# A change to a kernel

A Trainium2 kernel in Tile. Each change is traced through the code before it is run; then its result is given, and at the end why.

## The inputs

From the reference program:

~~~python
D_MODEL = 1024
BATCH = 1
SEQ = 256
DEPTH = 1
MIX_WIDTH = D_MODEL
MLA_WIDTH = MIX_WIDTH // 2
RET_WIDTH = MIX_WIDTH - MLA_WIDTH
MLA_HEADS = 4
MLA_NOPE_DIM = 128
MLA_ROPE_DIM = 64
MLA_QK_DIM = MLA_NOPE_DIM + MLA_ROPE_DIM
MLA_V_DIM = MLA_WIDTH // MLA_HEADS
MLA_Q_RANK = 256
MLA_KV_RANK = 128
Q_BLOCK = 128
RET_HEADS = 4
RET_HEAD_DIM = RET_WIDTH // RET_HEADS
RET_CHUNK = 128
MEM_TOKENS = 256
CROSS_HEADS = 4
CROSS_HEAD_DIM = D_MODEL // CROSS_HEADS
N_GROUPS = 4
EXPERTS_PER_GROUP = 8
N_EXPERTS = N_GROUPS * EXPERTS_PER_GROUP
TOP_K = 2
EXPERT_FF = 256
ROPE_BASE = 10000.0
EPS = 1e-6
NEG_INF = -1e30
IN_SPLITS = (MLA_Q_RANK, MLA_KV_RANK, MLA_ROPE_DIM, RET_WIDTH, RET_WIDTH, RET_WIDTH, RET_WIDTH)
IN_COLS = sum(IN_SPLITS)
DEPTH_2 = 2
HEAD_DIM = 64
FOX_HEADS = 8
FOX_WIDTH = FOX_HEADS * HEAD_DIM
POOL_GROUPS = 4
POOL_WINDOWS = (2, 4, 8, 16)
POOL_WIDTH = D_MODEL - FOX_WIDTH
POOL_GROUP_DIM = POOL_WIDTH // POOL_GROUPS
RWKV_HEADS = D_MODEL // HEAD_DIM
def setup_inputs(seed=0):
    out = dict(first_inputs(seed))
    for name, value in second_inputs(seed + 1).items():
        if name != "x":
            out[name + "_2"] = value
    return out
def setup_inputs(seed=0):
    import zlib
    import numpy as np
    out = dict(_drawn_inputs(seed))
    spreads = {}
    factors = {'mla_q_norm_g': 7.082,
     'mla_kv_norm_g': 8.0,
     'mla_q_qk_g': 8.0,
     'mla_k_qk_g': 8.0,
     'ret_gn_g': 13.815,
     'cross_norm_g': 8.0,
     'mem_norm_g': 4.01,
     'cross_q_qk_g': 4.271,
     'cross_k_qk_g': 4.673,
     'hy_f_bias_2': 21.808,
     'hy_q_gain_2': 118.944,
     'hy_k_gain_2': 123.4,
     'rw_k_k_2': 200.0,
     'rw_ln_b_2': 200.0,
     'moe_norm_g': 8.0,
     'router_b_group': 8.0,
     'router_b_expert': 8.0,
     'ffn_norm_2': 3.246,
     'hy_pool_scale_2': 33.063,
     'rw_w0_2': 3.654,
     'rw_w1_2': 8.0,
     'rw_w2_2': 8.0,
     'rw_a0_2': 2.776,
     'rw_a1_2': 3.354,
     'rw_a2_2': 3.321,
     'rw_k_a_2': 20.662,
     'rw_r_k_2': 2.979,
     'rw_ln_w_2': 44.842}
    for name, (base, spread) in spreads.items():
        noise = np.random.default_rng([zlib.crc32(name.encode()), seed]).standard_normal(out[name].shape)
        drawn = base * np.exp(spread * noise) if base else spread * noise
        out[name] = __import__('jax').numpy.asarray(drawn.astype(out[name].dtype))
    for name, factor in factors.items():
        out[name] = (out[name] * factor).astype(out[name].dtype)
    return out
~~~

## The kernel

This version passes the check below. Parts that the changes do not touch are left out, as marked.

~~~python
import math
from contextlib import ExitStack, contextmanager
from itertools import chain
import numpy as np
import concourse.bass as bass
import concourse.tile as tile
from concourse import mybir
F32 = mybir.dt.float32
F32R = mybir.dt.float32r
I32 = mybir.dt.int32
U32 = mybir.dt.uint32
AF = mybir.ActivationFunctionType
# ... lines 13 to 15 left out
P = 128
D = 1024
T = 256
# ... lines 19 to 103 left out
    def __init__(self, b, nk, tag, bufs, pool=None):
# ... lines 105 to 122 left out
class Norm:
    def __init__(self, b, x, gain, pool=None, tag="f"):
        self.b, self.x, self.gain = b, x, gain
        self.f = Feat(b, 8, tag, None if pool else b.nf, pool)
        self.ss = b.small.tile([P, 2, 2], F32, name=b.nm("nss"))
    def half(self, c):
        b = self.b
        for i in range(2 * c, 2 * c + 2):
# ... lines 131 to 134 left out
            for k in range(2):
                f1, f2 = self.f.k(2 * i + k)
                src = ps[:, k * T : (k + 1) * T]
                g = self.gain[:, 2 * i + k : 2 * i + k + 1]
# ... lines 139 to 157 left out
class Block:
    def __init__(self, ctx, tc, I, C, out, dbg=None, phases="ABCDEFG"):
        self.ctx, self.tc, self.nc, self.I, self.C, self.out = ctx, tc, tc.nc, I, C, out
# ... lines 161 to 163 left out
        self.wp = e(tc.tile_pool(name="wp", bufs=1))
# ... lines 165 to 171 left out
        self.held = {}
# ... lines 173 to 196 left out
            with tc.tile_pool(name="pC", bufs=1, reuse_waits="tile") as self.pp:
# ... lines 198 to 229 left out
    def t(self, shape, tag, bufs=1, dt=F32):
        pool = self.small if shape[-1] * (shape[1] if len(shape) > 2 else 1) <= 32 else self.side or self.pp
        return pool.tile(list(shape), dt, tag=tag, bufs=bufs, name=self.nm(tag))
    def s2(self, n, p=P):
        return self.pp.tile([P, 512], F32, tag="s2", bufs=self.n2, name=self.nm("s2"))[:p, :n]
    def s4(self, n, p=P):
        return self.pp.tile([P, 1024], F32, tag="s4", bufs=self.n4, name=self.nm("s4"))[:p, :n]
    def psa(self, w=512):
        return self.pa.tile([P, 512], F32, tag="acc", name=self.nm("acc"))[:, :w]
# ... lines 239 to 261 left out
    def ts(self, out, a, s1, s2=None, op0=ALU.mult, op1=None):
        if op1 is None:
            self.nc.vector.tensor_scalar(out, a, s1, None, op0)
        else:
            self.nc.vector.tensor_scalar(out, a, s1, s2, op0, op1)
# ... lines 267 to 363 left out
        at = 0
# ... lines 365 to 386 left out
    def norm_diag(self, x):
        out = []
        for t in range(2):
# ... lines 390 to 394 left out
            dg = self.t([P, P], "diag", 2)
            self.ts(dg, self.ident, r)
            out.append(dg)
# ... lines 398 to 403 left out
    def spread(self, rs):
        ps = self.psb(T)
        for t in range(2):
            dg = self.t([P, P], "diag", 2)
            self.nc.gpsimd.tensor_tensor(dg, self.ident, rs[t].broadcast_to([P, P]), ALU.mult)
            self.mm(ps[:, t * P : (t + 1) * P], self.ones, dg, True, True)
# ... lines 410 to 412 left out
    def ssq_heads(self, src, H, W):
# ... lines 414 to 418 left out
        sq = self.s2(512).rearrange("p (h w) -> p h w", h=H)
# ... lines 420 to 422 left out
    def rope_tables(self, rx):
# ... lines 424 to 430 left out
        ang = self.s2(2 * n).rearrange("p (t n) -> p t n", t=2)
        for t in range(2):
            self.ts(ang[:, t, :], inv, posf[:, t : t + 1])
        kk = self.s2(2 * n).rearrange("p (t n) -> p t n", t=2)
# ... lines 435 to 455 left out
    def rope(self, out, x, t, half, H, off):
        c = self.cos[:, t, off : off + half].unsqueeze(1).broadcast_to([P, H, half])
        s = self.sin[:, t, off : off + half].unsqueeze(1).broadcast_to([P, H, half])
        m = self.s2(H * 2 * half).rearrange("p (h w) -> p h w", h=H)
# ... lines 460 to 462 left out
        o = self.s2(H * 2 * half).rearrange("p (h w) -> p h w", h=H)
# ... lines 464 to 467 left out
    def softmax(self, ps, n, H, scale, diag=None):
        if diag is None:
            src = ps
        else:
            s = self.s2(H * n).rearrange("p (h n) -> p h n", h=H)
# ... lines 473 to 481 left out
        p = self.s2(H * n).rearrange("p (h n) -> p h n", h=H)
# ... lines 483 to 491 left out
        nc, I = self.nc, self.I
# ... lines 493 to 549 left out
    def junk(self):
        return self.s2(512).bitcast(mybir.dt.bfloat16)
    def lin_res(self, f, w, x, after=None, parts=((0, (0, 1), 0), (1, (0, 1), 1))):
# ... lines 553 to 563 left out
        nc, I = self.nc, self.I
# ... lines 565 to 669 left out
    def units(self, scores, turn, us, n, after=None):
# ... lines 671 to 714 left out
    def head_norm(self, dst, gain, c, todo, he):
        def go(t, ps):
            pv = ps.rearrange("p (h w) -> p h w", h=2)
            r = self.rstd(self.ssq_heads(pv, 2, 256), 1.0 / 256, he()[t])
            def late():
                n = self.t([P, 512], "rr", 4)
                for h in range(2):
                    self.stt(n[:, h * 256 : (h + 1) * 256], pv[:, h, :], r[:, h : h + 1], gain)
# ... lines 723 to 733 left out
        nc, I = self.nc, self.I
# ... lines 735 to 754 left out
        nc, I = self.nc, self.I
# ... lines 756 to 793 left out
    def cross_out(self, o, x, after=None):
# ... lines 795 to 813 left out
    def phase_c(self, x, o):
        nc, I = self.nc, self.I
        self.n2 = 4
        self.ring += [self.pp] * NPC
        ones = self.ones
        strict, iota = (self.pp.tile([P, n], F32, name="c_" + k) for k, n in (("strict", P), ("iota", 68)))
        wr = self.pp.tile([P, 8, 36], F32, name="wr")
        nc.gpsimd.dma_start(wr, I["router"].rearrange("(k p) c -> p k c", p=P))
        bb = self.vec_b(I["rowC"], 36, "rowC")
        for tl, k in ((strict, "strict"), (iota, "iota")):
            nc.gpsimd.dma_start(tl, self.C[k])
        gain = self.col["moe_norm_g"]
        for k in range(8):
            self.ts(wr[:, k, :], wr[:, k, :], gain[:, k : k + 1])
        xT = [self.t([P, 8, P], "xs", 2) for t in range(2)]
        ss = self.t([P, 2, 2], "ssC")
        pl = self.psb(72).rearrange("p (t e) -> p t e", t=2)
        def half(c):
            sl = slice(c * 512, c * 512 + 512)
            for t in range(2):
                ps = self.psb(512)
                for j in range(4):
                    self.tr(ps[:, j * P : (j + 1) * P], x[:, t, (4 * c + j) * P : (4 * c + j + 1) * P])
                pv = ps.rearrange("p (k c) -> p k c", k=4)
                if t:
                    nc.vector.tensor_copy(xT[t][:, 4 * c : 4 * c + 4, :], pv)
                else:
                    ins = nc.scalar.copy(xT[t][:, 4 * c : 4 * c + 4, :], pv)
                for k in range(4 * c, 4 * c + 4):
                    self.mm(pl[:, t, :], xT[t][:, k, :], wr[:, k, :], k == 0 and t == 0, k == 7)
            with self.tc.issue_after(ins.ins):
                for t in range(2):
                    self.act(self.junk()[:, :512], x[:, t, sl], AF.Square, accum_out=ss[:, t, c : c + 1])
        if o is None:
            half(0)
            half(1)
            self.ring += [self.pp] * 8
        else:
            with self.right("pS") as self.sp:
                self.cross_out(o, x, half)
                self.load_experts(NPC)
            self.po_.__exit__(None, None, None)
            p3 = self.right("pX")
            self.ring += [p3.__enter__()] * 8
        self.ring += [self.wp] * 5
        self.load_experts(31 + NPC - self.ahead)
        s2 = self.t([P, 2], "ssD")
        self.tt(s2, ss[:, :, 0], ss[:, :, 1], ALU.add)
        r = self.rstd(s2, 1.0 / D, EPS, self.small.tile([P, 2], F32, name="rC"))
        lg = self.pp.tile([P, 2, 36], F32, name="lg")
        self.tt(lg, pl, r.unsqueeze(2).broadcast_to([P, 2, 36]), ALU.mult)
        route = self.route(lg, bb, iota)
        A = next(route)
        pp = self.psb(64).rearrange("p (t e) -> p t e", t=2)
        self.mm(pp, strict, A, True, False)
        self.mm(pp[:, 1, :], ones, A[:, 0, :], False, True)
        pos = self.pp.tile([P, 2, 32], F32, name="pos")
        self.ts(pos, A, -1e6, 1e6, ALU.mult, ALU.add)
        self.tt(pos, pos, pp, ALU.add)
        def slots(g):
            m = self.t([P, 2, 4, 32], "Pm", 2)
            es = slice(4 * g, 4 * g + 4)
            for t in range(2):
                self.tt(m[:, t], pos[:, t, es].unsqueeze(2).broadcast_to([P, 4, 32]), iota[:, :32].unsqueeze(1).broadcast_to([P, 4, 32]), ALU.is_equal)
                ins = nc.vector.tensor_scalar(m[:, t], m[:, t], r[:, t : t + 1], None, ALU.mult)
            return m, ins.ins
        Pm, ins = slots(0)
        with self.tc.issue_after(ins):
            G = next(route)
            ri = self.t([P, 2], "ri", 1)
            nc.vector.reciprocal(ri, r)
            Gi = self.pp.tile([P, 2, 32], F32, name="Gi")
            self.tt(Gi, G, ri.unsqueeze(2).broadcast_to([P, 2, 32]), ALU.mult)
            over = self.pp.tile([P, 2, 32], F32, name="over")
            self.ts(over, pp, 32.0, op0=ALU.is_ge)
            self.tt(over, over, G, ALU.mult)
        acc = [self.psa(512) for _ in range(4)]
        for g in range(8):
            if g == 4:
                cnt = self.psb(32)
                with self.tc.issue_after(last.ins):
                    for t in range(2):
                        self.mm(cnt, ones, A[:, t, :], t == 0, t == 1)
                mx = self.pp.tile([P, 1], F32, name="mxc")
# ... lines 898 to 906 stand in the diff
                self.tt(PG[:, t], Pm[:, t], Gi[:, t, es].unsqueeze(2).broadcast_to([P, 4, 32]), ALU.mult)
            xs = self.t([P, 8, P], "xs", 2)
            def gather(b):
                ps = self.psb(256)
                for j in range(2):
                    k = 2 * b + j
                    for t in range(2):
                        self.mm(ps[:, j * P : (j + 1) * P], x[:, t, k * P : (k + 1) * P], Pm[:, t].rearrange("p e s -> p (e s)"), t == 0, t == 1)
                gb = gain[:, 2 * b : 2 * b + 2].unsqueeze(2).broadcast_to([P, 2, P])
                return nc.vector.tensor_tensor(xs[:, 2 * b : 2 * b + 2, :], ps.rearrange("p (k c) -> p k c", k=2), gb, ALU.mult)
            def up(k):
                w = self.expert(24 * g + 2 * k)
                for j in range(4):
                    self.mm(gu[32 * j : 32 * j + 32, :], xs[:, k, 32 * j : 32 * j + 32], w[j], k == 0, k == 7)
                self.load_experts(2)
            gather(0)
            gu = self.psb(512)
            for k in range(4):
                up(k)
                if k < 3:
                    got = gather(k + 1)
            pT = self.t([P, T], "pgT", 2)
            ps = self.psb(T)
            for t in range(2):
                self.tr(ps[:, t * P : (t + 1) * P], PG[:, t].rearrange("p e s -> p (e s)"))
            nc.vector.tensor_copy(pT, ps)
            for k in range(4, 8):
                up(k)
            h = self.s2(512)
            self.act(h[:, :256], gu[:, :256], AF.Silu)
            self.tt(h[:, :256], h[:, :256], gu[:, 256:], ALU.mult)
            hT = self.t([P, 2, P], "hT", 2)
            ps = self.psb(256)
# ... lines 940 to 945 stand in the diff
                    w = self.expert(24 * g + 16 + 4 * n + 2 * k)
                    for j in range(4):
                        self.mm(py[32 * j : 32 * j + 32, :], hT[:, k, 32 * j : 32 * j + 32], w[j], k == 0, k == 1)
                    self.load_experts(2)
                y = self.s2(512)
                self.act(y, py)
                for t in range(2):
                    last = self.mm(acc[2 * t + n], pT[:, t * P : (t + 1) * P], y, g == 0, g == 7)
            if g < 7:
                with self.tc.issue_after(got.ins):
                    Pm, _ = slots(g + 1)
        for n in range(2):
            for t in range(2):
                sl = slice(n * 512, (n + 1) * 512)
                self.tt(x[:, t, sl], acc[2 * t + n], x[:, t, sl], ALU.add)
        if o is not None:
            p3.__exit__(None, None, None)
        return x
    def expert(self, i):
        w = [self.we.pop(i), self.we.pop(i + 1)]
        return [w[j // 2][:, j % 2, :] for j in range(4)]
    def overflow(self, x, r, gain, over, acc):
        nc = self.nc
        W = self.I["experts"].rearrange("(g n h) p c -> g n h p c", n=12, h=2)
# ... lines 970 to 976 stand in the diff
                for j in range(4):
                    self.mm(ps[:, j * P : (j + 1) * P], x[:, t, (4 * b + j) * P : (4 * b + j + 1) * P], dg, True, True)
                gb = gain[:, 4 * b : 4 * b + 4].unsqueeze(2).broadcast_to([P, 4, P])
                self.tt(hT[t][:, 4 * b : 4 * b + 4, :], ps.rearrange("p (k c) -> p k c", k=4), gb, ALU.mult)
        with self.tc.For_i(0, 8) as g:
            gd = bass.ds(g, 1)
            for e in range(4):
                col = self.t([P, 2], "ocol")
                for t in range(2):
                    nc.vector.tensor_copy(col[:, t : t + 1], ov[:, t, gd, e])
                h = self.s2(512).rearrange("p (b c) -> p b c", b=2)
                for b in range(2):
                    c0 = e % 2 * 512 + b * P
                    pg, pu = self.psb(T), self.psb(T)
                    for u, ps in enumerate((pg, pu)):
                        for k0 in (0, 4):
                            w = self.s2(512).rearrange("p (k f) -> p k f", k=4)
                            nc.sync.dma_start(w, W[gd, k0 : k0 + 4, e // 2, :, c0 + 256 * u : c0 + 256 * u + P].rearrange("g n p f -> p (g n) f"))
                            for t in range(2):
                                for k in range(4):
                                    self.mm(ps[:, t * P : (t + 1) * P], w[:, k, :], hT[t][:, k0 + k, :], k0 + k == 0 and t == 0, k0 + k == 7)
                    self.act(h[:, b, :], pg, AF.Silu)
                    self.tt(h[:, b, :], h[:, b, :], pu, ALU.mult)
                for n in range(2):
                    c0 = e % 2 * 512
                    ps = [self.psb(512) for _ in range(2)]
                    for b in range(2):
                        dn = self.s2(512)
                        nc.sync.dma_start(dn, W[gd, 8 + 2 * n + b, e // 2, :, c0 : c0 + 512].rearrange("g p f -> p (g f)"))
                        for t in range(2):
                            self.mm(ps[t], h[:, b, t * P : (t + 1) * P], dn, b == 0, b == 1)
                    for t in range(2):
                        y = self.s2(512)
                        self.ts(y, ps[t], col[:, t : t + 1])
                        self.mm(acc[2 * t + n], self.ident, y, False, False)
    def route(self, lg, bb, iota):
        nc = self.nc
        tl = lambda n, *s: self.pp.tile([P, *s], F32, name=n)
        red = nc.vector.tensor_reduce
        b2 = lambda ap, n: ap.unsqueeze(2).broadcast_to([P, 2, n])
        by4 = lambda ap: ap.rearrange("p t (g e) -> p t g e", g=4)
        of4 = lambda ap: ap.unsqueeze(3).broadcast_to([P, 2, 4, 8])
        def best(v, nm_):
            top, at = tl(nm_ + "m", 8), self.pp.tile([P, 8], U32, name=nm_ + "i")
            nc.vector.max(top, v)
            nc.vector.max_index(at, top, v)
            return at
        def softmax(v, n, nm_):
            mx, e, sm = tl(nm_ + "x", 2), tl(nm_ + "e", 2, n), tl(nm_ + "s", 2)
            red(mx, v, AX.X, ALU.max)
            self.tt(e, v, b2(mx, n), ALU.subtract)
            self.act(e, e, AF.Exp)
            red(sm, e, AX.X, ALU.add)
            nc.vector.reciprocal(sm, sm)
            self.tt(e, e, b2(sm, n), ALU.mult)
            return e
        gl, el = lg[:, :, :4], lg[:, :, 4:]
        gbi, eb, out, lm, sb, A, G = (tl(n, 2, w) for n, w in (("gbi", 8), ("eb", 32), ("gout", 4), ("lm", 32), ("sb", 32), ("A", 32), ("G", 32)))
        nc.vector.memset(gbi, 2 * NEG)
        both = range(2)
        self.tt(gbi[:, :, :4], gl, bb[:, :4].unsqueeze(1).broadcast_to([P, 2, 4]), ALU.add)
        self.tt(eb, el, bb[:, 4:].unsqueeze(1).broadcast_to([P, 2, 32]), ALU.add)
        gi = [best(gbi[:, t], f"g{t}") for t in both]
        for t in both:
            self.ts(out[:, t], iota[:, :4], gi[t][:, :1], NEG, ALU.not_equal, ALU.mult)
        self.tt(by4(sb), by4(eb), of4(out), ALU.add)
        ei = [best(sb[:, t], f"e{t}") for t in both]
        for t in both:
            self.ts(A[:, t], iota[:, :32], ei[t][:, :1], op0=ALU.is_equal)
        for t in both:
            last = nc.vector.scalar_tensor_tensor(A[:, t], iota[:, :32], ei[t][:, 1:2], A[:, t], ALU.is_equal, ALU.add)
        yield A
        self.tt(by4(lm), by4(el), of4(out), ALU.add)
        gp = softmax(gl, 4, "gp")
        for t in both:
            self.stt(gp[:, t], iota[:, :4], gi[t][:, :1], gp[:, t], ALU.is_equal)
        gw = tl("gw", 2)
        red(gw, gp, AX.X, ALU.add)
        p = softmax(lm, 32, "ep")
        self.tt(G, p, A, ALU.mult)
# ... lines 1057 to 1085 left out
    def phase_d(self, x, with_ffn):
        nc, I = self.nc, self.I
        I = {k[:-2]: v for k, v in I.items() if k.endswith("_2")}
# ... lines 1089 to 1122 left out
        def pools():
            for g in range(0, 4, 2):
# ... lines 1125 to 1129 left out
                pl = self.s2(512)
# ... lines 1131 to 1202 left out
        for h0 in range(0, 8, 4):
# ... lines 1204 to 1210 left out
            z = self.s2(512).rearrange("p (b c) -> p b c", b=2)
# ... lines 1212 to 1216 left out
    def phase_f(self, x, with_ffn):
        nc = self.nc
        I = {k[3:-2]: v[0] for k, v in self.I.items() if k.startswith("rw_")}
# ... lines 1220 to 1235 left out
        dg = self.norm_diag([x[:, 0, :], x[:, 1, :]])
# ... lines 1237 to 1239 left out
        for b in range(4):
            ps = self.psb(512)
            for k in range(2):
                for t in range(2):
                    self.mm(ps[:, k * T + t * P : k * T + (t + 1) * P], x[:, t, (2 * b + k) * P : (2 * b + k + 1) * P], dg[t], True, True)
# ... lines 1245 to 1258 left out
        def mix(i, f=None, blocks=range(0, 8, 2)):
            f = f or self.new_f()
            for b in blocks:
                xm = self.s2(512).rearrange("p (k c) -> p k c", k=2)
# ... lines 1263 to 1283 left out
        def low_split(ps, func, n):
            u = self.s2(T, n)
# ... lines 1286 to 1390 left out
        def k_evac(j, ps):
            sl = slice(2 * j, 2 * j + 2)
            sq, am, bo = self.s2(512), self.s2(512), self.s2(512)
# ... lines 1394 to 1400 left out
            nx = self.s2(512).rearrange("p (t h w) -> p t h w", t=2, h=4)
# ... lines 1402 to 1426 left out
        be = fmt(0)
# ... lines 1428 to 1463 left out
        for s in range(31):
            n, m = 31 - s, s + 1
            pr = self.s2(n * m).rearrange("p (a b) -> p a b", a=n)
# ... lines 1467 to 1559 left out
        held = {}
# ... lines 1561 to 1567 left out
        gb = [[self.s2(512) for _ in range(2)] for _ in range(2)]
# ... lines 1569 to 1578 left out
        for hb in range(2):
            sl = slice(hb * 512, (hb + 1) * 512)
            ln = [self.s2(512) for _ in range(2)]
# ... lines 1582 to 1669 left out
        self.held = held
# ... lines 1671 to 1678 left out
        self.held = {}
# ... lines 1680 to 1700 left out
    def ffn(self, x, l):
        nc, I = self.nc, self.I
# ... lines 1703 to 1707 left out
        acc = [self.psa(512) for _ in range(4)]
        n = F // 256
        def down(c, h12):
# ... lines 1711 to 1716 left out
            for b, t, m in steps:
                self.mm3(
                    acc[2 * t + m],
# ... lines 1720 to 1724 left out
        for c in range(n):
# ... lines 1726 to 1736 left out
            h = self.s2(512)
# ... lines 1738 to 1746 left out
        for t in range(2):
            for m in range(2):
                sl = slice(m * 512, (m + 1) * 512)
                self.stt(x[:, t, sl], acc[2 * t + m], rx[t], x[:, t, sl], ALU.mult, ALU.add)
        return x
    def group_norm(self, ps, H, W, eps, engines=2, root=False):
# ... lines 1753 to 1766 left out
        y = self.s2(512)
# ... lines 1768 to 1789 left out
    arrays, I, C = {}, {}, {}
# ... lines 1791 to 1795 left out
        I[name] = nc.dram_tensor(f"in_{name}_dram", a.shape, mybir.dt.from_np(a.dtype), kind="ExternalInput").ap()
# ... lines 1797 to 1805 left out
~~~

## The check

Each version is built for the chip and then run in the instruction-level simulator with its race detector on. The run must end, and the outputs must be finite and agree with the reference within bounds. A version can fail by a data race, a semaphore race, a deadlock, NaN or inf, wrong values, a read of memory that it has not written, or a refusal by the build. The simulator fills memory that was never written with NaN and refuses most reads of bytes that still belong to an earlier tile. Tile gives a tile its slot at its first write; tiles of one tag take their slots in the order in which the code first writes them, while other ready work may be reordered; a deadlock over slots is found when the kernel is built. The race detector takes semaphore waits and drains, with what follows from them, as order. Queue order serves between TensorE's matmuls and transposes, except in the row-tile case below; on another engine it does not order a compute instruction's write after an earlier compute instruction's read, whatever the distance. It also counts as data races, when nothing orders them, two engines on one PSUM bank and 32-partition quadrant, reads included; two matmuls from different row tiles of one tiling mode into one bank and quadrant; and two Pool instructions in which different Q7 cores both read or both write the same 16 partitions, the cores being counted from each operand's start partition. A wait on an engine's compute instruction covers its earlier compute instructions. Most reads of SBUF or PSUM bytes last written under another tensor's name are refused, padding included.

## Change 1, to the kernel above

~~~diff
--- before.py
+++ after.py
@@ -898,9 +898,6 @@
                 nc.vector.tensor_reduce(mx, cnt, AX.X, ALU.max)
                 mxi = self.pp.tile([P, 1], I32, name="mxi")
                 nc.vector.tensor_copy(mxi, mx)
-                most = nc.values_load(mxi[0:1, 0:1], min_val=0, max_val=T)
-                with self.tc.If(most > 32):
-                    self.overflow(x, r, gain, over, acc)
             es = slice(4 * g, 4 * g + 4)
             PG = self.t([P, 2, 4, 32], "PG", 2)
             for t in range(2):
@@ -940,6 +937,10 @@
             for k in range(2):
                 self.tr(ps[:, k * P : (k + 1) * P], h[:, k * P : (k + 1) * P])
             self.act(hT, ps.rearrange("p (k c) -> p k c", k=2))
+            if g == 7:
+                most = nc.values_load(mxi[0:1, 0:1], min_val=0, max_val=T)
+                with self.tc.If(most > 32):
+                    self.overflow(x, r, gain, over, acc)
             for n in range(2):
                 py = self.psb(512)
                 for k in range(2):
@@ -970,7 +971,7 @@
         ov = over.rearrange("p t (g e) -> p t g e", e=4)
         hT = [self.t([P, 8, P], "xs", 2) for _ in range(2)]
         for t in range(2):
-            dg = self.t([P, T], "pgT", 2)[:, :P]
+            dg = self.s2(P)
             self.ts(dg, self.ident, r[:, t : t + 1])
             for b in range(2):
                 ps = self.psb(512)
~~~

### Trace

1. The diff, in order.
   - Hunk 1, at `g == 4`: drops `values_load`, `tc.If` and the `overflow` call. The `cnt`, `mx` and `mxi` writes stay.
   - Hunk 2, at `g == 7`: puts the load, the If and the call after `self.act(hT, ...)` and before the two `py` rounds. Touches tags `xs`, `s2`, `ocol`, the `psb` banks and the four `acc` banks.
   - Hunk 3: `dg` moves from tag `pgT` (2 slots, [P, 256]) to tag `s2` (`self.n2 = 4`, [P, 512]), of which 128 columns are used.

2. Names at the new place. `mxi` is bound and written at `g == 4` by `nc.vector.tensor_copy(mxi, mx)`, three trips before the load. It is a `pp` tile, and no printed later allocation reuses it. `over` is last written by `self.tt(over, over, G, ALU.mult)`, and is not written in the loop. `r`, `gain` and `acc` are bound before the loop. Inside `overflow`, `hT` is local, so the outer `hT` keeps its binding for `lhsT` at `n = 0`. Every read has its writer.

3. Does `x` still hold the old input? The only write to it in this part is `self.tt(x[:, t, sl], acc[2 * t + n], x[:, t, sl], ALU.add)`, after the `g` loop. The overflow gathers therefore read the same bytes as at trip 4.

4. Slots of `xs`, two of them. Trips 0 to 7 each take one, after the two `xT` tiles. At trip 7 the live one is `xs(7)`; `xs(6)` had its last read in `up(7)` of trip 6. `overflow` asks for two: the first takes the slot of `xs(6)`, the second that of `xs(7)`. Is `xs(7)` still needed? Its last reader is `up(7)` in `for k in range(4, 8)`, written before the If. Nothing after the If reads it, so both slots become free with no cycle.

5. Slots of `pgT`. At trip 7 `pT(7)` is live across the If, because `self.mm(acc[2 * t + n], pT[...], y, ...)` follows. With the old `dg` lines, two more tiles would have been requested while one slot was pinned, and on rotation the second would meet `pT(7)`. Hunk 3 takes `dg` out of this tag, so only `pT` tiles remain there.

6. Slots of `s2`, four. At the If, the trip's `h` has been read by both `self.tr` calls, written earlier. The `y` tiles of trip 6 were read by `acc` matmuls earlier too. None is pinned across the If. `dg(0)` and `dg(1)` are each read by eight matmuls and then die. In the loop one expert has `h` pinned while `w` tiles pass through; later `h`, `dn` and `y` stand together: three with one spare. The `dg` tiles are dead before `For_i` needs those slots. After the If, `y = self.s2(512)` needs one. No wait closes on itself.

7. Shape of the new `dg`: `s2(P)` gives `[:128, :128]` in F32. `self.ts(dg, self.ident, r[:, t : t + 1])` writes all 128 columns and the matmul takes exactly those. No stale column is read. Element type and width match the old slice, and SBUF does not grow: `s2` slots are already [P, 512].

8. PSUM. Four banks are `acc`, leaving at most four of the eight for other live tiles. At the If, `gu(7)` was read by the Silu and the multiply, and the transpose `ps` by `self.act(hT, ...)`. `py` is not yet written. `overflow` needs `pg` and `pu`, or its pair `ps`, while no outside `psb` tile stays pinned; `cnt` died at trip 4. The pool's count is in left-out lines, but the need is no higher than at trip 4.

9. Accumulation. At trip 0 `g == 0` starts each `acc` group. Trips 1 to 6 add. At the old place trips 0 to 3 had been added; now 0 to 6 have. The overflow calls `self.mm(acc[2 * t + n], self.ident, y, False, False)`, with no start. The Trainium skill's PSUM page says a matmul without `first_mm` adds where the bit is set; the bits were set over all 512 columns at trip 0. Other starts go to other banks. Trip 7 then adds and closes with `g == 7`, after the overflow. Does a closed group get reopened? No, the If precedes both `n` rounds. Only the order of the fp32 sums differs.

10. Banks and engines: every `acc` write is by TensorE with K = 128, so no row tiles differ. The readers of `acc` are the final adds, after both. Inside the loop, pairs such as `self.act(h, pg)` and `self.tt(h, h, pu)` are unchanged and ordered by tile dependencies.

11. Expert weights. `self.expert(24 * g + 16 + ...)` at trip 7 pops tiles 184 to 191. Loads run at least about 31 ahead, so they were requested before the If; their readers stand after it. Does `overflow` need a ring slot? Its `w` and `dn` come from `s2`, so it waits on none of these. The body of `load_experts` is left out.

12. `issue_after` users. `with self.tc.issue_after(last.ins)` at `g == 4` uses `last` of trip 3, still outside any If. `slots(g + 1)` is skipped at trip 7. The removed If takes no required wait with it: `Pm(4)` and the weights have their own dependencies.

13. Weighing. No step found a fault. The riskiest access is `dg` beside a live `pT(7)`, closed by `dg = self.s2(P)`; next is the `xs` reuse, closed by `up(7)` preceding the If. What remains is risk from left-out pool code. The forecast is that the version passes.

Verdict before the run: it passes the check (chance of passing: 86 in 100).

### Result

The version passed the check. It also gave the right result on a Trainium2 chip.

## Why change 1 passed

A near version deadlocked:

~~~text
DeadlockException: Deadlock detected!
Tile w_1248_4784 (needed by I-4785, InstDMACopy from kernel.py::302) is waiting for a slot of tag 'w' of pool 'wp' (bufs=5); all of that tag's slots are held by w_1213_4636, w_1216_4654, w_1219_4672, w_1222_4690, w_1239_4739.
Tile pgT_1059_3972 (needed by I-3969, BassTileConditionalBlock from kernel.py::934) is waiting for a slot of tag 'pgT' of pool 'pC' (bufs=2); only 1 of that tag's slots is held (by pgT_1055_3934), but this control-flow block can't start until as many are free as its body uses.
If the tiles on a line above must be live at the same time, raise bufs= for their tag or give some of them another tag.
[cut]
~~~

From that version to this one:

~~~diff
--- before.py
+++ after.py
@@ -930,8 +930,4 @@
             for k in range(4, 8):
                 up(k)
-            if g == 7:
-                most = nc.values_load(mxi[0:1, 0:1], min_val=0, max_val=T)
-                with self.tc.If(most > 32):
-                    self.overflow(x, r, gain, over, acc)
             h = self.s2(512)
             self.act(h[:, :256], gu[:, :256], AF.Silu)
@@ -942,4 +938,8 @@
                 self.tr(ps[:, k * P : (k + 1) * P], h[:, k * P : (k + 1) * P])
             self.act(hT, ps.rearrange("p (k c) -> p k c", k=2))
+            if g == 7:
+                most = nc.values_load(mxi[0:1, 0:1], min_val=0, max_val=T)
+                with self.tc.If(most > 32):
+                    self.overflow(x, r, gain, over, acc)
             for n in range(2):
                 py = self.psb(512)
@@ -972,5 +972,5 @@
         hT = [self.t([P, 8, P], "xs", 2) for _ in range(2)]
         for t in range(2):
-            dg = self.t([P, T], "pgT", 2)[:, :P]
+            dg = self.s2(P)
             self.ts(dg, self.ident, r[:, t : t + 1])
             for b in range(2):
~~~

The riskiest point is a control-flow block placed while `pT` of trip 7 is live. `nc.vector.tensor_copy(pT, ps)` stands before the If, and its readers, `self.mm(acc[2 * t + n], pT[:, t * P : (t + 1) * P], y, ...)`, stand after it.

The near version kept `dg = self.t([P, T], "pgT", 2)[:, :P]` in `overflow`. The message gives the rule: the block "can't start until as many are free as its body uses". The body used both slots of `pgT`. One was held by pgT_1055_3934, likely `pT` of trip 7, whose readers come after the block. The stalled `w` load is likely downstream: the five held weight tiles would be read behind the block.

`dg = self.s2(P)` takes the body out of `pgT`. The body's `s2` and `xs` tiles meet nothing pinned: `h` was last read by the `self.tr` calls, and `xs` of trip 7 by `up(7)`, all before the If. In the kernel before the change the old `dg` line was safe because the If at `g == 4` came before that trip's `pT`, with the trip 3 reads already written. Moving the If past `h` is not named by the message; that move alone was not run.

The trace in hindsight. Step 5 decided it, with steps 4, 6 and 8 for the other tags. Step 5 is false in its mechanism: "the second would meet `pT(7)`". By the message the whole block waits at its start for two free `pgT` slots, with one held, before any `dg` is placed. Steps 4 and 6 show nothing pinned across the If, which also satisfies that rule. Recounted: eight matmuls per `dg`, tiles 184 to 191 at trip 7, and sums of trips 0 to 6 before the overflow all hold. Step 8 left the bank count open, and step 11's "about 31 ahead" leaves out `NPC`: the printed `self.load_experts(31 + NPC - self.ahead)` puts the loads 31 + `NPC` ahead. The result settles the slots of the build; whether the tested inputs enter the overflow branch is not shown by it.

To carry over. When a Tile conditional block is moved into a loop body, list each tag of which its body first writes tiles and check that as many of the tag's slots are free at its start as those tiles take, counting as held every tile written before the block and read after it.
